# A change to a kernel

A Trainium2 kernel in Tile. Each change is traced through the code before it is run; then its result is given, and at the end why.

## The inputs

From the reference program:

~~~python
D_MODEL = 1024
BATCH = 1
SEQ = 512
DEPTH = 1
N_HEADS = 8
HEAD_DIM = 64
N_KV_GROUPS = 2
HEADS_PER_GROUP = N_HEADS // N_KV_GROUPS
ATTN_WIDTH = N_HEADS * HEAD_DIM
KV_WIDTH = N_KV_GROUPS * HEAD_DIM
CMP_BLOCK = 32
CMP_STRIDE = 16
CMP_HIDDEN = 128
SEL_BLOCK = 64
SEL_TOP = 16
WINDOW = 512
Q_CHUNK = 64
FORCE_BONUS = 1.0e4
NEG_INF = -1.0e30
CONV_CH = 512
CONV_WIDTH = 31
FFN_DIM = 2816
FFN_CONV_WIDTH = 3
NORM_EPS = 1e-6
IN_SIZES = (ATTN_WIDTH, KV_WIDTH, KV_WIDTH, KV_WIDTH, KV_WIDTH, KV_WIDTH, KV_WIDTH,
            3 * N_HEADS, 2 * CONV_CH, 2 * D_MODEL)
N_IN = sum(IN_SIZES)
DEPTH_2 = 2
GRID_W = 64
Q_BLOCK = 128
EPS = 1e-6
ROPE_THETA = 10000.0
A_HEADS = 8
A_KV_HEADS = 2
A_GROUPS = A_HEADS // A_KV_HEADS
A_Q = A_HEADS * HEAD_DIM
A_KV = A_KV_HEADS * HEAD_DIM
A_OUT = A_Q
B_HEADS = 8
B_NOPE = 64
B_ROPE = 32
B_V = 64
B_Q_LORA = 256
B_KV_LORA = 128
B_OUT = B_HEADS * B_V
C_HEADS = 16
C_KV_HEADS = 4
C_GROUPS = C_HEADS // C_KV_HEADS
WINDOW_2 = 128
def setup_inputs(seed=0):
    out = dict(first_inputs(seed))
    for name, value in second_inputs(seed + 1).items():
        if name != "x":
            out[name + "_2"] = value
    return out
def setup_inputs(seed=0):
    import zlib
    import numpy as np
    out = dict(_drawn_inputs(seed))
    spreads = {}
    factors = {'cmp_pe_k': 8.0,
     'cmp_pe_v': 2.926,
     'conv_dw_b': 3.756,
     'conv_ln_g': 2.813,
     'conv_ln_b': 7.92,
     'ffn_dw_b': 4.115,
     'norm_w_2': 8.0,
     'ada_b_2': 4.52,
     'a_q_norm_2': 8.0,
     'a_k_norm_2': 8.0,
     'b_q_lora_norm_2': 8.0,
     'b_kv_lora_norm_2': 8.0,
     'b_w_uq_2': 3.18,
     'b_w_uk_2': 3.374,
     'c_sink_2': 8.0,
     'final_norm_2': 2.842}
    for name, (base, spread) in spreads.items():
        noise = np.random.default_rng([zlib.crc32(name.encode()), seed]).standard_normal(out[name].shape)
        drawn = base * np.exp(spread * noise) if base else spread * noise
        out[name] = __import__('jax').numpy.asarray(drawn.astype(out[name].dtype))
    for name, factor in factors.items():
        out[name] = (out[name] * factor).astype(out[name].dtype)
    return out
~~~

## The kernel

This version passes the check below. Parts that the changes do not touch are left out, as marked.

~~~python
from contextlib import ExitStack
import numpy as np
import concourse.bacc as bacc
import concourse.bass as bass
import concourse.tile as tile
from concourse import mybir
from concourse.bass_utils import run_bass_kernel_spmd
F32 = mybir.dt.float32
F32R = mybir.dt.float32r
I32 = mybir.dt.int32
AF = mybir.ActivationFunctionType
OP = mybir.AluOpType
AX = mybir.AxisListType
S = 512
D = 1024
KT = D // 128
FFN = 2816
FT = FFN // 128
EPS = 1e-6
BIG = 1e30
VEC = {}
for _name, _n in (("g1", 8), ("g2", 8), ("fg", 8), ("fn", 8), ("c", 8), ("nw", 16), ("adab", 48),
# ... lines 23 to 25 left out
NVEC = sum(n for _, n in VEC.values())
CST = []
# ... lines 28 to 34 left out
NCST = [sum(n for _, n in d.values()) for d in CST]
def build(ctx, tc, I, out):
    nc = tc.nc
    PE, A, V, G = nc.tensor, nc.scalar, nc.vector, nc.gpsimd
    count = [0]
    pools = {}
    PSUM = bass.MemoryType.PSUM
    def pool(name, bufs, space=None):
        p = tc.tile_pool(name=name, bufs=bufs) if space is None else tc.tile_pool(name=name, bufs=bufs, space=space)
        pools[name] = ctx.enter_context(p)
    for name, bufs in (("k", 1), ("x", 8), ("h", 47), ("m", 8), ("p", 10), ("t", 6), ("wr", 2), ("wh", 4),
                       ("wl", 4), ("b", 2), ("r", 1), ("s", 8), ("z", 4)):
        pool(name, bufs)
    for name, bufs in (("pg", 2), ("ps", 3), ("pt", 2), ("po", 1)):
        pool(name, bufs, PSUM)
    def new(p, shape=(128, 512), dt=F32, tag=None):
        count[0] += 1
        return pools[p].tile(list(shape), dt, tag=tag or p, name=f"{p}{count[0]}")
    def f(ap):
        return ap.bitcast(F32)
    cst = [new("k", (128, NCST[0]), tag="cst"), None, None]
    vec = new("k", (128, NVEC), tag="vec")
    row = new("k", (128, 144), tag="row")
    X = [new("x") for _ in range(KT)]
    nc.sync.dma_start(X[0], I["xT"][0:128, :])
    nc.sync.dma_start(vec, I["vec"])
    def cv(name, i=0, n=1):
        o = VEC[name][0] + i
        return vec[:, o:o + n]
    def cc(name, i=0, n=None):
        for t, d in zip(cst, CST):
            if name in d:
                o, m = d[name]
                return t[:, o + i:o + i + (m if n is None else n)]
    def load_constants(z):
        cst[z] = new("k", (128, max(NCST[1:])), tag="cstz")
        nc.sync.dma_start(cst[z][:, 0:NCST[z]], I[f"cst{z}"])
    ident = cc("ident")
    ones = new("k", (128, 128), tag="ones")
    V.memset(ones, 1.0)
    wpools = [[("t", "wh", "wl", G), ("t", "wh", "wl", V), ("wr", "wh", "wl", G)]]
    wcount = [0]
    def wload(src, kt, n, p=None):
# ... lines 78 to 81 left out
        raw = new(pr, (128, 512))
# ... lines 83 to 88 left out
        return [(hi[:, i * n:(i + 1) * n], lo[:, i * n:(i + 1) * n]) for i in range(kt)]
    def wsplit(src, kt, n, p=None):
        w = []
        step = max(1, 512 // n)
        for k in range(0, kt, step):
            w += wload(src[:, k:min(kt, k + step), :], min(kt, k + step) - k, n, p[k // step] if isinstance(p, list) else p)
        return w
    def mm3(ps, ls, rs, start=True, stop=True):
        n = len(ls)
        for i, ((lh, ll), (rh, rl)) in enumerate(zip(ls, rs)):
            PE.matmul(ps, ll, rh, start=start and i == 0, stop=False)
            PE.matmul(ps, lh, rl, start=False, stop=False)
            PE.matmul(ps, lh, rh, start=False, stop=stop and i == n - 1)
    gcount = [0]
    def gemm_bank():
        return new("pg")
    def wide_bank():
        gcount[0] += 1
        return new(("pg", "ps", "pg", "ps", "ps")[gcount[0] % 5])
    def split(src, scale=None, lo_engine=None, shape=(128, 512), p="h"):
        hi = new(p, shape, F32R)
        lo = new(p, shape, F32R)
        if scale is None:
            A.activation(hi, src, AF.Copy)
            (lo_engine or V).tensor_sub(lo, src, f(hi))
        else:
            A.activation(hi, src, AF.Copy, scale=scale)
            V.scalar_tensor_tensor(lo, src, scale, f(hi), op0=OP.mult, op1=OP.subtract)
        return hi, lo
    def newton(x):
        n = x.shape[1]
        y = new("s", (128, 20))[:, :n]
        t = new("s", (128, 20))[:, :n]
        V.tensor_scalar(y.bitcast(I32), x.bitcast(I32), -0.5, float(0x5F3759DF), op0=OP.mult, op1=OP.add)
        for _ in range(3):
            V.tensor_mul(t, y, y)
            V.scalar_tensor_tensor(t, t, -0.5, x, op0=OP.mult, op1=OP.mult)
            V.scalar_tensor_tensor(y, t, 1.5, y, op0=OP.add, op1=OP.mult)
        return y
    def rsqrt(src, scale, eps):
        x = new("s", (128, 20))[:, :src.shape[1]]
        V.tensor_scalar(x, src, scale, eps, op0=OP.mult, op1=OP.add)
        return newton(x)
    def row_bcast(col, tag="ps"):
        ps = new(tag)
        for i in range(col.shape[1]):
            PE.matmul(ps[:, i * 128:(i + 1) * 128], col[:, i:i + 1].to_broadcast([128, 128]), ident,
                      start=True, stop=True)
        return ps
    def to_sbuf(ps, tag="R"):
        t = new("r", tag=tag)
        V.tensor_copy(t, ps)
        return t
    class Squares:
        def __init__(self, a=0, b=512):
            self.c = slice(a, b)
            self.acc = self.last = None
        def put(self, t):
            if self.acc is None:
                self.acc = t
            else:
                if self.last is not None:
                    if not self.own:
                        t0, self.acc = self.acc, new("z", (128, 542))[:, 0:512]
                        V.tensor_add(self.acc[:, self.c], t0[:, self.c], self.last[:, self.c])
                        self.own = True
                    else:
                        V.tensor_add(self.acc[:, self.c], self.acc[:, self.c], self.last[:, self.c])
                self.last = t
        own = False
        def add(self, src, scale=1.0):
            t = new("p")
            A.activation(t[:, self.c], src[:, self.c], AF.Square, scale=scale)
            self.put(t)
        def sums(self):
            st = new("ps")
            n = 0
            for i in range(self.c.start, self.c.stop, 128):
                PE.matmul(st[:, n:n + 1], self.acc[:, i:i + 128], ones[:, 0:1], start=True, stop=False)
                PE.matmul(st[:, n:n + 1], self.last[:, i:i + 128], ones[:, 0:1], start=False, stop=True)
                n += 1
            return st[:, 0:n]
    def stack_q(src, r0, scale):
        st = new("h", dt=F32R)
        o = 64 - r0
        A.activation(st[r0:r0 + 64], src[r0:r0 + 64], AF.Copy, scale=scale)
        V.scalar_tensor_tensor(st[o:o + 64], src[r0:r0 + 64], scale, f(st[r0:r0 + 64]),
                               op0=OP.mult, op1=OP.subtract)
        return st
    def stack_k(src, r0, n=512, dst=None):
        kh, kl = dst or (new("h", dt=F32R), new("h", dt=F32R))
        o = 64 - r0
        A.activation(kh[r0:r0 + 64, :n], src[r0:r0 + 64, :n], AF.Copy)
        V.tensor_sub(kl[r0:r0 + 64, :n], src[r0:r0 + 64, :n], f(kh[r0:r0 + 64, :n]))
        A.activation(kh[o:o + 64, :n], src[r0:r0 + 64, :n], AF.Copy)
        V.tensor_copy(kl[o:o + 64, :n], f(kl[r0:r0 + 64, :n]))
        return kh, kl
    def stack_v(src, heads, dst):
        s3 = src.rearrange("p (h d) -> p h d", d=64)
        A.activation(dst[:, :, 0:64], s3, AF.Copy)
        V.tensor_sub(dst[:, :, 64:128], s3, f(dst[:, :, 0:64]))
    def transpose_bank(parts):
        ps = new("pt")
        n = 0
        for src, o in parts:
            PE.transpose(ps[:, o:o + 128], src, ident)
            n = max(n, o + 128)
        hi = new("t", dt=F32R)
        lo = new("t", dt=F32R)
        A.activation(hi[:, :n], ps[:, :n], AF.Copy)
        V.tensor_sub(lo[:, :n], ps[:, :n], f(hi[:, :n]))
        return hi, lo
    def pv(o, v, pt, a, b, pa, start, stop):
        for z, t in enumerate(pt):
            PE.matmul(o[:, a:b], v, t[:, pa:pa + b - a], start=start and z == 0, stop=stop and z == 1)
    def o_half(o, head, dst):
        r0 = 64 * (head % 2)
        z = 64 - r0
        t = new("t")
        A.activation(t[r0:r0 + 64], o[z:z + 64], AF.Copy)
        V.tensor_add(dst[r0:r0 + 64], o[r0:r0 + 64], t[r0:r0 + 64])
    xg = []
    w0 = []
    for k in range(KT):
# ... lines 213 to 216 left out
        A.activation(hi, X[k], AF.Copy, scale=cv("g1", k))
        V.scalar_tensor_tensor(lo, X[k], cv("g1", k), f(hi), op0=OP.mult, op1=OP.subtract)
        xg.append((hi, lo))
        if k in (0, 2, 4, 6):
            w0 += wload(I["w_q"][k // 4][:, 2 * k % 8:2 * k % 8 + 4, :], 4, 128, ("m", "m"))
    pkv = []
    for b in range(2):
        pkv.append(gemm_bank())
        mm3(pkv[b], w0[8 * b:8 * b + 8], xg)
    total = Squares()
    for k in range(KT):
        total.add(X[k])
    nc.sync.dma_start(cst[0], I["cst0"])
    nc.sync.dma_start(row, I["row"])
    load_constants(1)
    r1 = rsqrt(total.sums(), 1.0 / D, EPS)
    R1 = to_sbuf(row_bcast(r1))
    def gemm(src, xs, kt=KT, bank=gemm_bank):
        w = wsplit(src, kt, 128)
        ps = bank()
        mm3(ps, w, xs)
        return ps
    def windows(ps, pe):
        t = new("p")
        V.tensor_mul(t, ps, R1)
        th, tl = split(t, p="p")
        Z = []
        for z in range(2):
            zh = new("h", (128, 8, 64), F32R)
            zl = new("h", (128, 8, 64), F32R)
            pz = pe[:, 8 * z:8 * z + 8]
            A.activation(zh[:, :, 63], pz, AF.Copy)
            V.tensor_sub(zl[:, :, 63], pz, f(zh[:, :, 63]))
            for zz, ss in ((zh, th), (zl, tl)):
                V.tensor_scalar(zz[:, :, 31], pz, 0.0, None, op0=OP.mult)
                for g in range(2):
                    for o in range(2):
                        dst = zz[64 * o:64 * o + 64, :, g * 32:g * 32 + 31]
                        src = f(ss[64 * g:64 * g + 64, 16 * o:16 * o + 496]).rearrange("p (n r) -> p r n", r=16)
                        src = src[:, 8 * z:8 * z + 8, :]
                        if zz is zh:
                            V.tensor_copy(dst, src)
                        else:
                            A.activation(dst, src, AF.Copy)
            Z += [(zh[:, r, :], zl[:, r, :]) for r in range(8)]
        return Z
    def compressed(Z, w1, w2):
        hp = gemm_bank()
        for r in range(0, 16, 2):
            wcount[0] += 1
            pr, p, _, eng = wpools[0][wcount[0] % len(wpools[0])]
            raw = new(pr, (128, 2, 128))
            w = new(("wh", "wl")[r // 2 % 2], (128, 2, 256), F32R)
            nc.sync.dma_start(raw, w1[:, r:r + 2, :])
            A.activation(w[:, :, 0:128], raw, AF.Copy)
            eng.tensor_sub(w[:, :, 128:256], raw, f(w[:, :, 0:128]))
            for i in range(2):
                for z in range(2):
                    PE.matmul(hp[0:64, 0:256], Z[r + i][z], w[:, i, :], start=r + i + z == 0, stop=r + i + z == 16)
        t = new("p")
        A.activation(t[0:64, 0:256], hp[0:64, 0:256], AF.Copy)
        hp = gemm_bank()[:, 0:64]
        for z in range(2):
            PE.matmul(hp, t[0:64, z * 128:(z + 1) * 128], ident[0:64, 0:64], start=z == 0, stop=z == 1)
        pc = new("s", (128, 1))
        V.tensor_copy(pc, hp[:, 63:64])
        hid = new("p", (128, 64))
        A.activation(hid, hp, AF.Gelu_apprx_tanh, bias=pc)
        V.memset(hid[:, 31:32], 0.0)
        V.memset(hid[:, 63:64], 0.0)
        hh, hl = split(hid, shape=(128, 64), p="p")
        w2r = new("p", (128, 64))
        nc.sync.dma_start(w2r, w2)
        return (hh, hl), split(w2r, shape=(128, 64), p="p")
    KB = []
    ZK = windows(pkv[0], cv("pek", 0, 16))
    ZV = windows(pkv[1], cv("pev", 0, 16))
    for b in range(2):
        ps = gemm(I["w_q"][2 + b], xg)
        t = new("p")
        V.tensor_mul(t, ps, R1)
        KB.append([stack_k(t, 0), stack_k(t, 64)])
    def natural(w, xs, n, i, bank=gemm_bank):
        ps = bank()
        mm3(ps[:, 0:n], [(xh[:, i * 128:(i + 1) * 128], xl[:, i * 128:(i + 1) * 128]) for xh, xl in xs], w)
        return ps
    VB = []
    GN = new("k", (128, 4, 24), tag="gates")
    w = wsplit(I["w_v"], KT, 280, ("m", "h"))
    for i in range(4):
        ps = natural(w, xg, 280, i)
        t = new("p")
        A.activation(t[:, 0:280], ps[:, 0:280], AF.Copy, scale=r1[:, i:i + 1])
        vt = new("h", (128, 4, 128), F32R)
        stack_v(t[:, 0:256], 4, vt)
# ... lines 312 to 314 left out
    def conv_input(c):
        pa = gemm(I["w_u"][2 * c], xg)
        ta = new("p")
        V.tensor_mul(ta, pa, R1)
        pgt = gemm(I["w_u"][2 * c + 1], xg)
        tg = new("p")
# ... lines 321 to 329 left out
    def query_pair(m):
        ps = gemm(I["w_q"][4 + m], xg)
        t = new("p")
        V.tensor_mul(t, ps, R1)
        return [stack_q(t, 0, 0.125), stack_q(t, 64, 0.125)]
    def group_compressed(g, q):
        bias = new("b")
# ... lines 337 to 355 left out
        V.tensor_reduce(out=mx, in_=p3, op=OP.max, axis=AX.X)
        V.tensor_tensor(p3, p3, mx.unsqueeze(2).to_broadcast([128, 16, 32]), op=OP.subtract)
        A.activation(p, p, AF.Exp)
        V.tensor_reduce(out=sm, in_=p3, op=OP.add, axis=AX.X)
# ... lines 360 to 363 left out
        G.tensor_tensor(p3, p3, sm.unsqueeze(2).to_broadcast([128, 16, 32]), op=OP.mult)
        ct = new("pt")
        for i in range(4):
            PE.transpose(ct[:, i * 128:(i + 1) * 128], p[:, i * 128:(i + 1) * 128], ident)
        return split(ct)
    QG = [query_pair(0)]
    hk, w2k = compressed(ZK, I["cmp_k_w1"], I["cmp_k_w2"])
    kp = gemm_bank()
    mm3(kp[0:64, 0:64], [w2k], [hk])
    KC = new("k", (128, 2, 2, 32), F32R, "kc")
    k3 = kp[0:64, 0:64].rearrange("p (g n) -> p g n", g=2)
    A.activation(KC[0:64, :, 0], k3, AF.Copy)
    V.tensor_sub(KC[0:64, :, 1], k3, f(KC[0:64, :, 0]))
    V.tensor_copy(KC[64:128], f(KC[0:64]))
    QG[0] += query_pair(1)
    hv, w2v = compressed(ZV, I["cmp_v_w1"], I["cmp_v_w2"])
    VC = []
    for g in range(2):
        vp = gemm_bank()
        mm3(vp[0:32, 0:64], [(hv[0][:, g * 32:g * 32 + 32], hv[1][:, g * 32:g * 32 + 32])], [w2v])
        vt = new("k", (128, 1, 128), F32R, tag=f"vc{g}")
        stack_v(vp[0:32, 0:64], 1, vt[0:32])
# ... lines 386 to 389 left out
    def b1_scores(h, b, q, bias):
        g = h // 4
        u = [new("p"), new("p"), new("p")]
        P = [u[0][:, 0:128], u[1][:, 0:256], u[0][:, 128:512], u[2][:, 0:512]]
# ... lines 394 to 410 left out
        pt = transpose_bank([(P[i][:, 0:128], i * 128) for i in range(4)])
        pv(o, VB[0][:, v, :], pt, 0, 512, 0, b == 0, False)
        pt = transpose_bank([(P[i][:, 128:256], (i - 1) * 128) for i in range(1, 4)] + [(P[3][:, 384:512], 384)])
        pv(o, VB[1][:, v, :], pt, 128, 512, 0, False, False)
        pv(o, VB[3][:, v, :], pt, 384, 512, 384, False, False)
        pt = transpose_bank([(P[i][:, 256:384], (i - 2) * 128) for i in (2, 3)])
# ... lines 417 to 422 left out
    wpools[0] = [("wr", "wh", "wl", G)]
    OF = []
    prev = None
    for h in range(8):
# ... lines 427 to 433 left out
        bias = new("b")
# ... lines 435 to 437 left out
        for b in range(2):
            P = b1_scores(h, b, qs[h % 4], bias)
# ... lines 440 to 445 left out
    OS = [split(t, lo_engine=G) for t in OF]
    def merge_gates(m):
        gts = []
        for b in range(2):
            ps = gemm(I["w_g"][2 * m + b], xg)
            t = new("m" if m < 4 else "h")
            V.tensor_mul(t, ps, R1)
            gts.append(t)
        return gts
    GM = []
# ... lines 456 to 464 left out
    mp = new("ps")
    PE.matmul(mp, ones, total.acc, start=True, stop=False)
    PE.matmul(mp, ones, total.last, start=False, stop=True)
# ... lines 468 to 472 left out
    RV = to_sbuf(row_bcast(rsqrt(total.sums(), 1.0 / 512, EPS)), "R'")
    ZS = []
    for c in range(4):
        V.tensor_mul(conv[c], conv[c], RV)
        A.activation(conv[c], conv[c], AF.Silu, scale=cv("lng", c), bias=cv("lnb", c))
        ZS.append(split(conv[c]))
    MG = []
    for m in range(KT):
        gts = GM[m]
        w = wsplit(I["w_br"][m], 8, 128)
        for b, src in enumerate((OS, ZS)):
            A.activation(gts[b], gts[b], AF.Sigmoid)
            ps = wide_bank()
            mm3(ps, w[4 * b:4 * b + 4], src)
            V.tensor_mul(gts[b], ps, gts[b])
        G.tensor_add(gts[0], gts[0], gts[1])
        MG.append(split(gts[0]))
    HG = []
    total = Squares()
    for m in range(KT):
        ps = gemm(I["w_o"][m], MG, bank=wide_bank)
        V.tensor_add(X[m], X[m], ps)
        HG.append(split(X[m], cv("g2", m)))
        total.add(X[m])
    R2 = to_sbuf(row_bcast(rsqrt(total.sums(), 1.0 / D, EPS), "po"), "R'")
    ca = new("k", (128, 8), tag="ca")
    A.activation(ca, cv("c", 0, 8), AF.Silu)
    MD = [new("k", (128, 24), tag=f"md{l}") for l in range(2)]
    def modulation(l, n):
        acc = new("z", (128, 542))[:, 0:512]
        for k in range(KT):
            raw = new("z", (128, 542))[:, 0:512]
            nc.sync.dma_start(raw, I["ada_w"][l, k * 128:(k + 1) * 128, n * 512:(n + 1) * 512])
            if k == 0:
                V.tensor_scalar(acc, raw, ca[:, 0:1], None, op0=OP.mult)
            else:
                V.scalar_tensor_tensor(acc, raw, ca[:, k:k + 1], acc, op0=OP.mult, op1=OP.add)
        mp = new("po")
        for c in range(4):
            PE.matmul(mp[:, c:c + 1], acc[:, c * 128:(c + 1) * 128], ones[:, 0:1], start=True, stop=True)
        V.tensor_add(MD[l][:, 4 * n:4 * n + 4], mp[:, 0:4], cv("adab", 24 * l + 4 * n, 4))
    wpools[0] = [("wr", "wh", "wl", G), ("t", "m", "m", G)]
    for half in range(2):
        ACTV = []
        for j in range(11 * half, 11 * half + 11):
            cs = []
            for b in range(2):
                m = 2 * j + b
                ps = gemm(I["w_up"][m], HG, bank=wide_bank)
                u = new("p", (128, 514))
                V.memset(u[:, 0:2], 0.0)
                V.tensor_mul(u[:, 2:514], ps, R2)
                t = new("p")
                A.activation(t, u[:, 0:512], AF.Identity, scale=cv("fw", 3 * m), bias=cv("fb", m))
                for i in (1, 2):
                    V.scalar_tensor_tensor(t, u[:, i:i + 512], cv("fw", 3 * m + i), t, op0=OP.mult, op1=OP.add)
                cs.append(t)
            A.activation(cs[0], cs[0], AF.Silu)
            G.tensor_mul(cs[0], cs[0], cs[1])
            ACTV.append(split(cs[0]))
            if j % 11 < 6:
                modulation(half, j % 11)
        n = 7 if half else 11
        if half:
            wpools[0] = [("wr", "wh", "wl", G), ("t", "wh", "wl", G)]
        for m in range(KT):
            ps = gemm(I["w_dn"][m][:, 11 * half:11 * half + n, :], ACTV, n, wide_bank)
            V.tensor_add(X[m], X[m], ps)
    def by_halves(src, k0, k1, xs, evac, raw):
        ws = []
        wpools[0] = [(raw, "h", "h", G), (raw, "h", "h", V)]
        for th in range(2):
            c = slice(256 * th, 256 * th + 256)
            for m in range(KT):
                if th == 0:
                    ws.append(wsplit(src[m][:, k0:k1, :], k1 - k0, 128))
                ps = wide_bank()
                mm3(ps[:, 0:256], ws[m], [(a[:, c], b[:, c]) for a, b in xs])
                evac(th, m, ps[:, 0:256], c)
            wpools[0] = [("wr", "wh", "wl", G)]
            yield th, c
    def modulated(k, gain, shift, R, c):
        t = new("p")
        V.scalar_tensor_tensor(t[:, c], X[k][:, c], gain, R, op0=OP.mult, op1=OP.mult)
        if c.start == 0:
            H[k] = (new("h", dt=F32R), new("h", dt=F32R))
        hi, lo = H[k]
        A.activation(hi[:, c], t[:, c], AF.Identity, bias=shift)
        V.scalar_tensor_tensor(lo[:, c], t[:, c], shift, f(hi[:, c]), op0=OP.add, op1=OP.subtract)
    MOD = []
    for l in range(2):
        gn = new("k", (128, 8), tag=f"gnw{l}")
        V.scalar_tensor_tensor(gn, MD[l][:, 8:16], 1.0, cv("nw", 8 * l, 8), op0=OP.add, op1=OP.mult)
        MOD.append((MD[l], gn))
    md, gn = MOD[0]
    fgn = new("k", (128, 8), tag="fgn")
    V.tensor_mul(fgn, gn, cv("fg", 0, 8))
    H = [None] * KT
    sums = [[Squares(256 * th, 256 * th + 256) for _ in range(2)] for th in range(2)]
    def down(th, m, ps, c):
        V.tensor_add(X[m][:, c], X[m][:, c], ps)
        sums[th][0].add(X[m])
        sums[th][1].add(X[m], cv("fg", m))
    xr = []
    for th, c in by_halves(I["w_dn"], 18, 22, ACTV[7:], down, "t"):
        v = new("s", (128, 16))[:, 0:4]
        t = new("s", (128, 16))[:, 0:2]
        V.tensor_scalar(v[:, 0:2], sums[th][0].sums(), 1.0 / D, EPS, op0=OP.mult, op1=OP.add)
        V.tensor_scalar(t, v[:, 0:2], EPS, None, op0=OP.mult)
        V.scalar_tensor_tensor(v[:, 2:4], sums[th][1].sums(), 1.0 / D, t, op0=OP.mult, op1=OP.add)
        R = row_bcast(newton(v), "pt")
        for k in range(KT):
            modulated(k, fgn[:, k:k + 1], md[:, k:k + 1], R[:, 256:512], c)
        r0 = new("r", tag=("R", "R'")[th])
        A.activation(r0[:, c], R[:, 0:256], AF.Copy)
        xr.append((r0, c))
        if th == 0:
            wpools[0] = [("t", "wh", "wl", G), ("wr", "wh", "wl", V)]
# ... lines 591 to 603 left out
    def rope(dst, src, ctab, stab, heads, d, nb):
        cs = new("p")[:, 0:heads * d].rearrange("p (h d) -> p h d", d=d)
        sn = new("p")[:, 0:heads * d].rearrange("p (h d) -> p h d", d=d)
        V.tensor_tensor(cs, src, ctab.unsqueeze(1).to_broadcast([128, heads, d]), op=OP.mult)
        V.tensor_tensor(sn, src, stab.unsqueeze(1).to_broadcast([128, heads, d]), op=OP.mult)
        d5, c5, s5 = [t.rearrange("p h (b z d) -> p (h b) z d", b=nb, z=2) for t in (dst, cs, sn)]
        for z in range(2):
            V.tensor_tensor(d5[:, :, z], c5[:, :, z], s5[:, :, 1 - z], op=OP.add)
    KNT = new("h", (128, 4, 2, 64))
    VA, QN, KN, CN, KR = [], [], [], [], []
    ss = new("s", (128, 40), tag="ss")
    def key_values(i):
        ps = natural(wkv, H, 256, i, wide_bank)
        vt = new("h", (128, 2, 128), F32R)
        stack_v(ps[:, 128:256], 2, vt)
        VA.append(vt)
        t = new("p")
        A.activation(t[:, 0:128], ps[:, 0:128], AF.Square, scale=0.125)
        V.tensor_reduce(out=ss[:, 10 * i + 8:10 * i + 10], in_=t[:, 0:128].rearrange("p (h d) -> p h d", d=64),
                        op=OP.add, axis=AX.X)
        kn = KNT[:, i]
        rope(kn, ps[:, 0:128].rearrange("p (h d) -> p h d", d=64), tkc[:, i, :], tks[:, i, :], 2, 64, 2)
        KN.append(kn)
    def queries(i):
        ps = natural(wqa, H, 512, i, wide_bank)
        t = new("p")
        A.activation(t, ps, AF.Square, scale=0.125)
        V.tensor_reduce(out=ss[:, 10 * i:10 * i + 8], in_=t.rearrange("p (h d) -> p h d", d=64), op=OP.add, axis=AX.X)
        qn = new("h")
        rope(qn.rearrange("p (h d) -> p h d", d=64), ps.rearrange("p (h d) -> p h d", d=64), tqc[:, i, :],
             tqs[:, i, :], 8, 64, 2)
        QN.append(qn)
# ... lines 636 to 649 left out
        ps = natural(w, H, 416, i)
# ... lines 651 to 661 left out
    for r0, c in xr:
# ... lines 663 to 666 left out
    for i in range(4):
        latent_inputs(wc, i)
    def transposed(srcs, m=128, p="pt"):
        ps = new(p)
        for i, s in enumerate(srcs):
            PE.transpose(ps[0:m, i * 128:(i + 1) * 128], s, ident)
        return ps
    ps = transposed([kn.rearrange("p h d -> p (h d)") for kn in KN])
    KA = [stack_k(ps, 0), stack_k(ps, 64)]
    QS = []
    for m in range(4):
        ps = transposed([qn[:, m * 128:(m + 1) * 128] for qn in QN])
        QS += [stack_q(ps, 0, 0.125), stack_q(ps, 64, 0.125)]
    def dense_scores(qk):
        P = []
        for i in range(4):
            ps = new("ps")
            for z, (q, k) in enumerate(qk):
                PE.matmul(ps, q[:, i * 128:(i + 1) * 128], k, start=z == 0, stop=z == len(qk) - 1)
            nm = new("s", (128, 2))
            sm = new("s", (128, 2))
            V.reduce_max(out=nm[:, 0:1], in_=ps, axis=AX.X, negate=True)
            p = new("p")
            A.activation(p, ps, AF.Exp, bias=nm[:, 0:1], scale=1.0, accum_out=sm[:, 0:1])
            V.reciprocal(sm[:, 1:2], sm[:, 0:1])
            G.tensor_scalar(p, p, sm[:, 1:2], 0.0, op0=OP.mult, op1=OP.add)
            P.append(p)
        return P
    def dense_values(h, P, vs, dst):
        o = new("po")
        for j in range(4):
            pt = transpose_bank([(P[i][:, j * 128:(j + 1) * 128], i * 128) for i in range(4)])
            pv(o, vs[j], pt, 0, 512, 0, j == 0, j == 3)
        o_half(o, h, dst)
    def gate_tile(src):
        ps = gemm(src, H)
        t = new("m")
        A.activation(t, ps, AF.Silu)
        return t
    CQ, CK, KRP, QB, VM, WK = [], [], [], {}, [], []
    def latent_operands():
        for k in range(2):
            CQ.append(split(transposed([c[:, k * 128:(k + 1) * 128] for c in CN]), cv("cqg", k)))
        CK.append(split(transposed([c[:, 256:384] for c in CN]), cv("ckvg")))
        ps = transposed([c[:, 384:416] for c in CN], 32)
        KRP.extend([new("h", dt=F32R), new("h", dt=F32R)])
        A.activation(KRP[0][64:96], ps[0:32], AF.Copy)
        V.tensor_sub(KRP[1][64:96], ps[0:32], f(KRP[0][64:96]))
    def latent_queries(z):
        w = wsplit(I["w_uq"][z], 2, 384)
        for i in range(4):
            ps = gemm_bank()
            mm3(ps[:, 0:384], [(qh[:, i * 128:(i + 1) * 128], ql[:, i * 128:(i + 1) * 128]) for qh, ql in CQ], w)
            p3 = ps[:, 0:384].rearrange("p (h d) -> p h d", d=96)
            t = new("h", (128, 4, 96))
            A.activation(t[:, :, 0:64], p3[:, :, 0:64], AF.Copy)
            rope(t[:, :, 64:96], p3[:, :, 64:96], cc("rtc", i * 32, 32), cc("rts", i * 32, 32), 4, 32, 1)
            QB[z, i] = t
    def latent_values():
        w = wsplit(I["w_uv"], 1, 512)
        ch, cl = CK[0]
        for i in range(4):
            ps = gemm_bank()
            mm3(ps, [(ch[:, i * 128:(i + 1) * 128], cl[:, i * 128:(i + 1) * 128])], w)
            vs = []
            for z in range(2):
                vt = new("h", (128, 4, 128), F32R)
                stack_v(ps[:, z * 256:(z + 1) * 256], 4, vt)
                vs.append(vt)
            VM.append(vs)
        WK.append(wsplit(I["w_uk"], 1, 512)[0])
    GT = [None] * 8
    OC = []
    def dense_output(h, P, vs):
        if h % 2 == 0:
            OC.append(new("z", (128, 542))[:, 0:512])
        dst = OC[-1]
        dense_values(h, P, vs, dst)
        if h % 2:
            G.tensor_mul(dst, dst, GT[(h + 8 * (len(OC) > 4)) // 2])
            OC[-1] = split(dst, lo_engine=G)
    P = dense_scores([(QS[0], KA[0][0]), (QS[0], KA[0][1])])
    for h in range(8):
        g2 = (h + 1) // 4
        Pn = dense_scores([(QS[h + 1], KA[g2][0]), (QS[h + 1], KA[g2][1])]) if h < 7 else None
        if h < 4:
            for m in (2 * h, 2 * h + 1):
                GT[m] = gate_tile(I["w_gt"][m])
        dense_output(h, P, [v[:, h // 4, :] for v in VA])
        P = Pn
        if h == 3:
            latent_operands()
        if h == 4:
            latent_queries(0)
        if h == 5:
            latent_values()
    sc = 96 ** -0.5
    kpair = [None]
    def latent_scores(h):
        if h % 2 == 0:
            kpair[0] = gemm_bank()
            o = (h // 2) * 128
            mm3(kpair[0], [(WK[0][0][:, o:o + 128], WK[0][1][:, o:o + 128])], CK)
        r0 = 64 * (h % 2)
        ps = kpair[0]
        kh = new("h", dt=F32R)
        kl = new("h", dt=F32R)
        A.activation(kh[0:64], ps[r0:r0 + 64], AF.Copy)
        V.tensor_sub(kl[0:64], ps[r0:r0 + 64], f(kh[0:64]))
        V.tensor_copy(kh[64:96], f(KRP[0][64:96]))
        V.tensor_copy(kl[64:96], f(KRP[1][64:96]))
        ps = transposed([QB[h // 4, i][:, h % 4, :] for i in range(4)], 96)
        qh = new("h", dt=F32R)
        ql = new("h", dt=F32R)
        A.activation(qh[0:96], ps[0:96], AF.Copy, scale=sc)
        V.scalar_tensor_tensor(ql[0:96], ps[0:96], sc, f(qh[0:96]), op0=OP.mult, op1=OP.subtract)
        return dense_scores([(ql[0:96], kh[0:96]), (qh[0:96], kl[0:96]), (qh[0:96], kh[0:96])])
    def first_half(src, m):
        ps = gemm(src[m][:, 0:4, :], OC[0:4], 4)
        V.scalar_tensor_tensor(X[m], ps, md[:, 16 + m:17 + m], X[m], op0=OP.mult, op1=OP.add)
    P = latent_scores(0)
    for h in range(8):
        Pn = latent_scores(h + 1) if h < 7 else None
        dense_output(h, P, [v[h // 4][:, h % 4, :] for v in VM])
        P = Pn
        if h == 1:
            latent_queries(1)
        first_half(I["w_eo"], h)
    sums = [Squares(0, 256), Squares(256, 512)]
    def attn_out(th, m, ps, c):
        V.scalar_tensor_tensor(X[m][:, c], ps, md[:, 16 + m:17 + m], X[m][:, c], op0=OP.mult, op1=OP.add)
        sums[th].add(X[m])
    H = [None] * KT
    for th, c in by_halves(I["w_eo"], 4, 8, OC[4:], attn_out, "m"):
        R = row_bcast(rsqrt(sums[th].sums(), 1.0 / D, EPS), "pt")
        for k in range(KT):
            modulated(k, MOD[1][1][:, k:k + 1], MOD[1][0][:, k:k + 1], R[:, 0:256], c)
    md = MOD[1][0]
    VO = []
    wov = wsplit(I["w_ov"], KT, 256, ("m", "m"))
    for i in range(4):
        ps = natural(wov, H, 256, i, wide_bank)
        vt = new("h", (128, 4, 128), F32R)
        stack_v(ps[:, 0:256], 4, vt)
        VO.append(vt)
    KO = []
    for m in range(2):
        ps = gemm(I["w_ok"][m], H)
        KO += [stack_k(ps, 0), stack_k(ps, 64)]
    qpair = [None]
    def window_scores(h):
        if h % 2 == 0:
            qpair[0] = gemm(I["w_oq"][h // 2], H)
        q = stack_q(qpair[0], 64 * (h % 2), 0.125)
        kv = KO[h // 4]
        bias = new("b")
        G.tensor_scalar(bias[:, 0:384], cc("window"), cc("sl2", h, 1), 0.0, op0=OP.mult, op1=OP.add)
        nm = new("s", (128, 4), tag="wnm")
        sm = new("s", (128, 4), tag="wsm")
        sk = new("s", (128, 4), tag="wsk")
        u = [new("p"), new("p"), new("p")]
        P = [u[0][:, 0:256], u[1][:, 0:384], u[2][:, 0:384], u[0][:, 256:512]]
        for i in range(4):
            a, b = max(0, i - 1) * 128, min(4, i + 2) * 128
            w = b - a
            ps = new("ps")
            for z in range(2):
                PE.matmul(ps[:, :w], q[:, i * 128:(i + 1) * 128], kv[z][:, a:b], start=z == 0, stop=z == 1)
            o = 128 if i == 0 else 0
            p = P[i]
            V.tensor_tensor_reduce(out=p, in0=ps[:, :w], in1=bias[:, o:o + w], op0=OP.add, op1=OP.min,
                                   scale=-1.0, scalar=3e38, accum_out=nm[:, i:i + 1])
            V.tensor_scalar(nm[:, i:i + 1], nm[:, i:i + 1], nsink[:, h:h + 1], None, op0=OP.min)
            A.activation(p, p, AF.Exp, bias=nm[:, i:i + 1], scale=-1.0, accum_out=sm[:, i:i + 1])
        A.activation(sk, nm, AF.Exp, bias=row[:, 128 + h:129 + h], scale=1.0)
        V.tensor_add(sm, sm, sk)
        V.reciprocal(sm, sm)
        for i in range(4):
            G.tensor_scalar(P[i], P[i], sm[:, i:i + 1], 0.0, op0=OP.mult, op1=OP.add)
        return P
    def window_values(h, P, dst):
        o = new("po")
        def blk(i, j):
            c = (j - max(0, i - 1)) * 128
            return P[i][:, c:c + 128]
        def v(j):
            return VO[j][:, h // 4, :]
        pt = transpose_bank([(blk(0, 0), 0), (blk(1, 0), 128), (blk(2, 3), 256), (blk(3, 3), 384)])
        pv(o, v(0), pt, 0, 256, 0, True, False)
        pv(o, v(3), pt, 256, 512, 256, False, False)
        pt = transpose_bank([(blk(i, 1), i * 128) for i in range(3)])
        pv(o, v(1), pt, 0, 384, 0, False, False)
        pt = transpose_bank([(blk(i, 2), (i - 1) * 128) for i in range(1, 4)])
# ... lines 860 to 863 left out
    OC = []
    P = window_scores(0)
    for h in range(16):
        Pn = window_scores(h + 1) if h < 15 else None
# ... lines 868 to 874 left out
        P = Pn
# ... lines 876 to 878 left out
    for th, c in by_halves(I["w_oo"], 4, 8, OC[4:], attn_out, "m"):
        R = row_bcast(rsqrt(sums[th].sums(), 1.0 / D, EPS), "pt")
# ... lines 881 to 883 left out
def _cols(v):
    return v.reshape(-1, 128).T
def _kxn(w):
    k, n = w.shape
    return w.reshape(k // 128, 128, n).transpose(1, 0, 2)
def _mtiles(w):
    k, n = w.shape
    return w.reshape(k // 128, 128, n // 128, 128).transpose(2, 1, 0, 3)
def _constants():
# ... lines 893 to 895 left out
    c["sl1"] = np.tile(2.0 ** (-8.0 * np.arange(1, 9) / 8), (128, 1))
    c["sl2"] = np.tile(2.0 ** (-8.0 * np.arange(1, 17) / 16), (128, 1))
# ... lines 898 to 908 left out
    def table(pos):
        ang = pos.astype(np.float32)[:, :, None] * inv.astype(np.float32)
        return np.cos(ang), np.sin(ang)
# ... lines 912 to 924 left out
    def weave(x, y):
        x, y = _mtiles(x), _mtiles(y)
        return np.stack([x, y], 1).reshape((-1,) + x.shape[1:])
    r["xT"] = a["x"][0].T
    r["w_u"] = weave(ua, ug)
    r["w_q"] = _mtiles(np.concatenate([kc, vc, ks, kw, q], 1))
# ... lines 931 to 933 left out
        w1 = a[f"cmp_{n}_w1"][0].reshape(2, 16, 64, 128)
# ... lines 935 to 938 left out
    up = a["ffn_w_up"][0]
    r["w_up"] = weave(up[:, :FFN], up[:, FFN:])
    r["w_dn"] = _mtiles(a["ffn_w_down"][0])
# ... lines 942 to 947 left out
    r["w_gt"] = _mtiles(np.concatenate([gga, ggb], 1))
# ... lines 949 to 954 left out
    r["w_oq"] = _mtiles(o[:, :1024])
# ... lines 956 to 959 left out
    def woven(x):
        x = x.reshape(2, FT, 128, -1)
        return x.transpose(2, 1, 0, 3).reshape(128, -1)
    def pe(x):
        return x.reshape(2, 16, 64).transpose(0, 2, 1).reshape(128, 16)
# ... lines 965 to 981 left out
def kernel(**inputs):
    arrays = _arrays({k: np.asarray(v) for k, v in inputs.items()})
    nc = bacc.Bacc("TRN2", target_bir_lowering=False, num_devices=1)
    I = {}
    for name, x in arrays.items():
        I[name] = nc.dram_tensor(name, x.shape, mybir.dt.from_np(x.dtype), kind="ExternalInput").ap()
    out = nc.dram_tensor("out", (D, S), F32, kind="ExternalOutput").ap()
    with tile.TileContext(nc) as tc, ExitStack() as ctx:
        build(ctx, tc, I, out)
    r = run_bass_kernel_spmd(nc, [arrays], core_ids=[0])
    return np.ascontiguousarray(r.results[0]["out"].T)[None]
~~~

## The check

Each version is built for the chip and then run in the instruction-level simulator with its race detector on. The run must end, and the outputs must be finite and agree with the reference within bounds. A version can fail by a data race, a semaphore race, a deadlock, NaN or inf, wrong values, a read of memory that it has not written, or a refusal by the build. The simulator fills memory that was never written with NaN and refuses most reads of bytes that still belong to an earlier tile. Tile gives a tile its slot at its first write; tiles of one tag take their slots in the order in which the code first writes them, while other ready work may be reordered; a deadlock over slots is found when the kernel is built.

## Change 1, to the kernel above

~~~diff
--- before.py
+++ after.py
@@ -57,7 +57,7 @@
     row = new("k", (128, 144), tag="row")
     X = [new("x") for _ in range(KT)]
     nc.sync.dma_start(X[0], I["xT"][0:128, :])
-    nc.sync.dma_start(vec, I["vec"])
+    nc.sync.dma_start(vec[:, 0:8], I["vec"][:, 0:8])
     def cv(name, i=0, n=1):
         o = VEC[name][0] + i
         return vec[:, o:o + n]
@@ -227,8 +227,6 @@
     for k in range(KT):
         total.add(X[k])
     nc.sync.dma_start(cst[0], I["cst0"])
-    nc.sync.dma_start(row, I["row"])
-    load_constants(1)
     r1 = rsqrt(total.sums(), 1.0 / D, EPS)
     R1 = to_sbuf(row_bcast(r1))
     def gemm(src, xs, kt=KT, bank=gemm_bank):
@@ -260,7 +258,7 @@
                             A.activation(dst, src, AF.Copy)
             Z += [(zh[:, r, :], zl[:, r, :]) for r in range(8)]
         return Z
-    def compressed(Z, w1, w2):
+    def compressed(Z, w1):
         hp = gemm_bank()
         for r in range(0, 16, 2):
             wcount[0] += 1
@@ -285,11 +283,15 @@
         V.memset(hid[:, 31:32], 0.0)
         V.memset(hid[:, 63:64], 0.0)
         hh, hl = split(hid, shape=(128, 64), p="p")
-        w2r = new("p", (128, 64))
-        nc.sync.dma_start(w2r, w2)
-        return (hh, hl), split(w2r, shape=(128, 64), p="p")
+        return hh, hl
     KB = []
+    w2r = new("z", (128, 542))[:, 0:128]
+    nc.sync.dma_start(w2r[:, 0:64], I["cmp_k_w2"])
+    nc.sync.dma_start(w2r[:, 64:128], I["cmp_v_w2"])
+    w2h, w2l = split(w2r, shape=(128, 128), p="z")
+    w2k, w2v = [(w2h[:, i:i + 64], w2l[:, i:i + 64]) for i in (0, 64)]
     ZK = windows(pkv[0], cv("pek", 0, 16))
+    nc.sync.dma_start(vec[:, 8:NVEC], I["vec"][:, 8:NVEC])
     ZV = windows(pkv[1], cv("pev", 0, 16))
     for b in range(2):
         ps = gemm(I["w_q"][2 + b], xg)
@@ -300,6 +302,8 @@
         ps = bank()
         mm3(ps[:, 0:n], [(xh[:, i * 128:(i + 1) * 128], xl[:, i * 128:(i + 1) * 128]) for xh, xl in xs], w)
         return ps
+    load_constants(1)
+    nc.sync.dma_start(row, I["row"])
     VB = []
     GN = new("k", (128, 4, 24), tag="gates")
     w = wsplit(I["w_v"], KT, 280, ("m", "h"))
@@ -367,7 +371,7 @@
             PE.transpose(ct[:, i * 128:(i + 1) * 128], p[:, i * 128:(i + 1) * 128], ident)
         return split(ct)
     QG = [query_pair(0)]
-    hk, w2k = compressed(ZK, I["cmp_k_w1"], I["cmp_k_w2"])
+    hk = compressed(ZK, I["cmp_k_w1"])
     kp = gemm_bank()
     mm3(kp[0:64, 0:64], [w2k], [hk])
     KC = new("k", (128, 2, 2, 32), F32R, "kc")
@@ -376,7 +380,7 @@
     V.tensor_sub(KC[0:64, :, 1], k3, f(KC[0:64, :, 0]))
     V.tensor_copy(KC[64:128], f(KC[0:64]))
     QG[0] += query_pair(1)
-    hv, w2v = compressed(ZV, I["cmp_v_w1"], I["cmp_v_w2"])
+    hv = compressed(ZV, I["cmp_v_w1"])
     VC = []
     for g in range(2):
         vp = gemm_bank()
@@ -485,8 +489,9 @@
             ps = wide_bank()
             mm3(ps, w[4 * b:4 * b + 4], src)
             V.tensor_mul(gts[b], ps, gts[b])
-        G.tensor_add(gts[0], gts[0], gts[1])
+        V.tensor_add(gts[0], gts[0], gts[1])
         MG.append(split(gts[0]))
+    wpools[0] = [("wr", "wh", "wl", G), ("t", "m", "m", G)]
     HG = []
     total = Squares()
     for m in range(KT):
@@ -498,46 +503,69 @@
     ca = new("k", (128, 8), tag="ca")
     A.activation(ca, cv("c", 0, 8), AF.Silu)
     MD = [new("k", (128, 24), tag=f"md{l}") for l in range(2)]
-    def modulation(l, n):
-        acc = new("z", (128, 542))[:, 0:512]
-        for k in range(KT):
-            raw = new("z", (128, 542))[:, 0:512]
-            nc.sync.dma_start(raw, I["ada_w"][l, k * 128:(k + 1) * 128, n * 512:(n + 1) * 512])
-            if k == 0:
-                V.tensor_scalar(acc, raw, ca[:, 0:1], None, op0=OP.mult)
-            else:
-                V.scalar_tensor_tensor(acc, raw, ca[:, k:k + 1], acc, op0=OP.mult, op1=OP.add)
-        mp = new("po")
-        for c in range(4):
-            PE.matmul(mp[:, c:c + 1], acc[:, c * 128:(c + 1) * 128], ones[:, 0:1], start=True, stop=True)
-        V.tensor_add(MD[l][:, 4 * n:4 * n + 4], mp[:, 0:4], cv("adab", 24 * l + 4 * n, 4))
+    mods = [(l, n) for l in range(2) for n in range(6)]
+    pending = []
+    def modulation():
+        if mods:
+            l, n = mods.pop(0)
+            acc = new("z", (128, 542))[:, 0:512]
+            for k in range(KT):
+                raw = new("b") if k % 2 else new("z", (128, 542))[:, 0:512]
+                nc.sync.dma_start(raw, I["ada_w"][l, k * 128:(k + 1) * 128, n * 512:(n + 1) * 512])
+                if k == 0:
+                    V.tensor_scalar(acc, raw, ca[:, 0:1], None, op0=OP.mult)
+                else:
+                    V.scalar_tensor_tensor(acc, raw, ca[:, k:k + 1], acc, op0=OP.mult, op1=OP.add)
+            pending.append((l, n, acc))
+    def modulation_sums():
+        if pending:
+            l, n, acc = pending.pop(0)
+            mp = new("po")
+            for c in range(4):
+                PE.matmul(mp[:, c:c + 1], acc[:, c * 128:(c + 1) * 128], ones[:, 0:1], start=True, stop=True)
+            V.tensor_add(MD[l][:, 4 * n:4 * n + 4], mp[:, 0:4], cv("adab", 24 * l + 4 * n, 4))
+    def up(j):
+        cs = []
+        for b in range(2):
+            m = 2 * j + b
+            ps = gemm(I["w_up"][m], HG, bank=wide_bank)
+            u = new("p", (128, 514))
+            V.memset(u[:, 0:2], 0.0)
+            V.tensor_mul(u[:, 2:514], ps, R2)
+            t = new("p")
+            A.activation(t, u[:, 0:512], AF.Identity, scale=cv("fw", 3 * m), bias=cv("fb", m))
+            for i in (1, 2):
+                V.scalar_tensor_tensor(t, u[:, i:i + 512], cv("fw", 3 * m + i), t, op0=OP.mult, op1=OP.add)
+            cs.append(t)
+        A.activation(cs[0], cs[0], AF.Silu)
+        G.tensor_mul(cs[0], cs[0], cs[1])
+        ACTV.append(split(cs[0]))
     wpools[0] = [("wr", "wh", "wl", G), ("t", "m", "m", G)]
-    for half in range(2):
-        ACTV = []
-        for j in range(11 * half, 11 * half + 11):
-            cs = []
-            for b in range(2):
-                m = 2 * j + b
-                ps = gemm(I["w_up"][m], HG, bank=wide_bank)
-                u = new("p", (128, 514))
-                V.memset(u[:, 0:2], 0.0)
-                V.tensor_mul(u[:, 2:514], ps, R2)
-                t = new("p")
-                A.activation(t, u[:, 0:512], AF.Identity, scale=cv("fw", 3 * m), bias=cv("fb", m))
-                for i in (1, 2):
-                    V.scalar_tensor_tensor(t, u[:, i:i + 512], cv("fw", 3 * m + i), t, op0=OP.mult, op1=OP.add)
-                cs.append(t)
-            A.activation(cs[0], cs[0], AF.Silu)
-            G.tensor_mul(cs[0], cs[0], cs[1])
-            ACTV.append(split(cs[0]))
-            if j % 11 < 6:
-                modulation(half, j % 11)
-        n = 7 if half else 11
-        if half:
-            wpools[0] = [("wr", "wh", "wl", G), ("t", "wh", "wl", G)]
-        for m in range(KT):
-            ps = gemm(I["w_dn"][m][:, 11 * half:11 * half + n, :], ACTV, n, wide_bank)
-            V.tensor_add(X[m], X[m], ps)
+    ACTV = []
+    AHEAD = 2
+    for j in range(11 + AHEAD):
+        up(j)
+        modulation_sums()
+        if j in (1, 4, 7, 10):
+            modulation()
+    for m in range(KT):
+        ps = gemm(I["w_dn"][m][:, 0:11, :], ACTV, 11, wide_bank)
+        V.tensor_add(X[m], X[m], ps)
+        modulation_sums()
+        if m % 2:
+            modulation()
+    for j in range(11 + AHEAD, FT):
+        up(j)
+        modulation_sums()
+        if j in (14, 17, 20):
+            modulation()
+    wpools[0] = [("wr", "wh", "wl", G), ("t", "wh", "wl", G)]
+    for m in range(KT):
+        ps = gemm(I["w_dn"][m][:, 11:18, :], ACTV[11:], 7, wide_bank)
+        V.tensor_add(X[m], X[m], ps)
+        modulation_sums()
+        if m == 1:
+            modulation()
     def by_halves(src, k0, k1, xs, evac, raw):
         ws = []
         wpools[0] = [(raw, "h", "h", G), (raw, "h", "h", V)]
@@ -574,7 +602,7 @@
         sums[th][0].add(X[m])
         sums[th][1].add(X[m], cv("fg", m))
     xr = []
-    for th, c in by_halves(I["w_dn"], 18, 22, ACTV[7:], down, "t"):
+    for th, c in by_halves(I["w_dn"], 18, 22, ACTV[18:], down, "t"):
         v = new("s", (128, 16))[:, 0:4]
         t = new("s", (128, 16))[:, 0:2]
         V.tensor_scalar(v[:, 0:2], sums[th][0].sums(), 1.0 / D, EPS, op0=OP.mult, op1=OP.add)
~~~

### Trace

**Step 1. Hunks in order.**
- `vec` load: `nc.sync.dma_start(vec, I["vec"])` becomes a load of columns 0 to 7 only. Buffer: pool `k`, tag `vec`.
- The loads of `row` and `cst1` leave their place before `r1`.
- `compressed` loses `w2`; its two `p` tags for the second weight go.
- New `w2r`, `w2h`, `w2l` in pool `z` (4 slots), two DMAs and one `split`. `w2k`, `w2v` become 64-column slices.
- New `nc.sync.dma_start(vec[:, 8:NVEC], ...)` between `ZK = windows(...)` and `ZV = windows(...)`.
- `load_constants(1)` and the `row` load reappear after `natural`.
- The two `compressed` calls change their results.
- The `MG` addition moves from `G` to `V`; `wpools[0]` is set before the `HG` loop, using `t` and `m`.
- Modulation is split in two, with `mods` and `pending`; raw tiles alternate between `b` and `z`; the bank is `po`.
- The FFN loop is reshaped with `AHEAD = 2`; `ACTV` is one list of 22 pairs in `h`.
- `by_halves` receives `ACTV[18:]`.

**Step 2. The first `vec` load.** Who reads `vec` before the second load? The `xg` loop reads `cv("g1", k)` for k = 0 to 7. `g1` is the first name in the table with width 8, so columns 0 to 7 fit if offsets accumulate in the listed order (those lines are left out). The next printed reader is `windows(pkv[0], cv("pek", 0, 16))`.

**Step 3. The read of `pek`.** `cv` returns `vec[:, o:o + 16]`, sixteen columns. Only eight columns of `vec` have been written at that point of the program. Whatever `o` is, at least eight of the sixteen columns lie outside 0 to 7; with `g1` at 0 to 7, all sixteen do.
Inside `windows`, z = 0 takes `pz = pe[:, 0:8]` and z = 1 takes `pe[:, 8:16]`. The reads are `A.activation(zh[:, :, 63], pz, AF.Copy)`, `V.tensor_sub(zl[:, :, 63], pz, ...)` and `V.tensor_scalar(zz[:, :, 31], pz, 0.0, None, op0=OP.mult)`.
These instructions are traced during the call, which Python completes before it reaches `nc.sync.dma_start(vec[:, 8:NVEC], ...)`.

**Step 4. Could dependency tracking bring the DMA forward?** Dependencies follow the traced order. For these bytes the read is first and the write second, so the relation is write-after-read: the DMA waits for the readers of `windows(pkv[0])`. It cannot fill the columns before them. Could another writer exist? The left-out lines of the `xg` loop are unchanged from a version in which one load filled all of `vec`, and no printed line writes `vec` otherwise. The tag `vec` has a single tile in a slot of its own, so nothing earlier supplies data. The first `pz` reads therefore take never-written SBUF bytes, which the simulator fills with NaN. Multiplying by 0.0 would keep NaN too. This one is a fault on every schedule.

**Step 5. `ZV`.** `cv("pev", 0, 16)` is traced after the DMA of columns 8 to NVEC, so it has a writer and a read-after-write wait. Only `pek` is uncovered.

**Step 6. `row` and `cst1`.** `ident` lives in `cst0`, loaded before `row_bcast(r1)`. Between the old and the new place stand `windows`, `gemm` and `stack_k`, whose printed lines read neither `row` nor `cst[1]`. `GN` and the biases come later. No reader precedes them.

**Step 7. `w2r` and `z`.** Both DMAs write columns 0 to 63 and 64 to 127; the split reads 128 columns, all covered. Slots: `total.acc` is one, `w2r`, `w2h`, `w2l` three, which makes 4 of 4. `total.acc` ends at `sums()`, and `w2r` ends at its split. `w2h` and `w2l` stay until the `VC` products, with two slots left for others; printed code up to there needs none. The slices keep 64 columns against `hk` and `hv`, and the contraction remains 128 partitions.

**Step 8. `V.tensor_add(gts[0], ...)` and `wpools`.** Both operands are SBUF tiles starting at partition 0, so the quadrant warning of the Trainium skill's "VectorE: DVE Perf Modes" does not apply. The `m` slots wanted by the `w_o` weights belonged to `gts` of m < 4, whose last accesses are in the preceding loop and depend on nothing in `w_o`. No circular wait.

**Step 9. Slots of `h`.** `HG` holds 16. After up(0) to up(12), 13 pairs add 26: 42 of 47. The first down product reads `ACTV[0:11]`: `zip` stops at 11 weights and `n = len(ls)` is 11, so `stop` falls at i = 10. It frees 22, and up(13) to up(21) bring 18: 16 + 4 + 18 = 38. The second down product takes 7 weights against `ACTV[11:]`, indices 11 to 17. `by_halves` takes 18 to 21 with weight rows 18 to 21. The indices agree.

**Step 10. Modulation counts.** Calls: j = 1, 4, 7, 10 give four; odd m give four; j = 14, 17, 20 give three; m = 1 gives one. Twelve calls for twelve entries. The j = 10 entry is summed at j = 11, the m = 7 entry at j = 13, and the last at m = 2. All of `MD` is written before `MOD` reads it. Each `pending` holds one `acc`, leaving `z` slots for raw tiles. `raw` from `b` is 128 by 512, the shape that the DMA writes.

**Step 11. Weighing.** The allocation changes close by count, and the late constants have writers before their readers. The `pek` columns do not: their first read precedes their only write in traced order, and tracking fixes that order instead of repairing it. This is met early, in the first `windows` call, with certainty. The cause is a read of memory never written. The forecast is failure in that class.

Verdict before the run: it reads memory that it has not written, or goes out of bounds (chance of passing: 3 in 100).

### Result

The version read memory that it had not written, or went out of bounds.

~~~text
RuntimeError: Attempt to read data for sbuf tensor k2_107 (id: 7) accessed memory that's uninitialized
~~~

## Trying a fix

Step 3 found this fault. In the message, `k2` is the second tile made by `new`, which is `vec`; the suffix 107 and id 7 are the tool's own numbering. The uninitialized bytes are the `pek` columns, so their load must be traced before `ZK`.

~~~diff
--- before.py
+++ after.py
@@ -291,6 +291,6 @@
     w2h, w2l = split(w2r, shape=(128, 128), p="z")
     w2k, w2v = [(w2h[:, i:i + 64], w2l[:, i:i + 64]) for i in (0, 64)]
+    nc.sync.dma_start(vec[:, 8:NVEC], I["vec"][:, 8:NVEC])
     ZK = windows(pkv[0], cv("pek", 0, 16))
-    nc.sync.dma_start(vec[:, 8:NVEC], I["vec"][:, 8:NVEC])
     ZV = windows(pkv[1], cv("pev", 0, 16))
     for b in range(2):
~~~

With the second load traced first, columns 8 to NVEC have a writer before `pek` is read, and every read in `windows` waits for it. The split load of `vec` stays. No tile is added, so slot counts do not move. The remaining risk is a fault hidden behind this one: the three new `z` tiles, left-out readers of `row` or `cst1`, or the reshaped feed-forward loop. The printed code shows none, so a pass is likely. Chance of passing: 88 in 100.

The patched version passed the check.

The pass confirms that the reordered load cures the fault: the `pek` reads now have a traced writer. No run tested the late `row` and `cst1` loads or the `z` tiles alone, and the patched version was not run on a chip. The patch gives up only the load's place between `ZK` and `ZV`; the split of `vec` stays. The load could equally stand before the `w2r` lines.

## Why change 1 failed

The deciding rule is Tile's dependency tracking, which follows the order of the code: a read traced before its only write becomes write-after-read, so the DMA waits behind the reader.

The earlier kernel was protected by its single load of all of `vec`.

A chip would be harmed too (not run): the same order makes `windows` take whatever the bytes held in place of the position values.

The trace in hindsight. Steps 3 and 4 decided it.

One side count in step 1 is false: "its two `p` tags for the second weight go". There is one tag `p`, and three tiles go: `w2r` and the two from `split`.

The other counts hold: twelve `modulation` calls, 42 and 38 slots of `h`, `ACTV[18:]` for four rows.

The error in `vec`, together with the repair, bears out that no left-out line had written all of the `pek` columns before they were read. Step 2's offset of `g1` and step 6's late `row` and `cst1` rested partly on left-out lines. The patched version keeps the eight-column first load and both late loads and passes, so no reader of them came too early, though no run tested them alone. No second fault showed.

To carry over. When one load of a packed constant tile is split or delayed, compare the columns of every read with the columns written by loads that stand earlier in the code. In Tile a load written after the reader waits for it and cannot supply it.
